# A change to a kernel

A Trainium2 kernel in raw Bass. Each change is traced through the code before it is run; then its result is given, and at the end why.

## The inputs

From the reference program:

~~~python
D_MODEL = 1024
BATCH = 1
SEQ = 256
DEPTH = 1
SB_HEADS = 8
SB_HEAD_DIM = 64
MLA_HEADS = 8
QK_NOPE_DIM = 64
QK_ROPE_DIM = 32
V_HEAD_DIM = 64
Q_LORA_RANK = 256
KV_LORA_RANK = 128
SB_WIDTH = SB_HEADS * SB_HEAD_DIM
MLA_WIDTH = MLA_HEADS * V_HEAD_DIM
D_MIX = SB_WIDTH + MLA_WIDTH
IN_COLS = 3 * SB_WIDTH + Q_LORA_RANK + KV_LORA_RANK + QK_ROPE_DIM
D_FF = 2816
CONV_WIDTH = 3
PLE_DIM = 256
Q_BLOCK = 128
ROPE_THETA = 10000.0
NORM_EPS = 1e-6
MAX_POS_OFFSET = 4096
CHUNK = 64
D_MIX_2 = D_MODEL
C_CONV = D_MIX_2 // 4
CONV_WIDTH_2 = 31
N_HEADS = 8
HEAD_DIM = 64
D_ATT = N_HEADS * HEAD_DIM
D_Q_LAT = 256
D_KV_LAT = 128
IDX_HEADS = 8
IDX_DIM = 64
TOPK_MAX = 256
C_POOL = D_MIX_2 // 4
POOL_WINDOWS = (2, 4, 8, 16)
POOL_GROUP = C_POOL // 4
N_GROUPS = 4
EXPERTS_PER_GROUP = 8
N_EXPERTS = N_GROUPS * EXPERTS_PER_GROUP
D_EXPERT = 512
MOE_BLOCK = 128
EPS = 1e-6
IN_SPLITS = (C_CONV, C_CONV, D_Q_LAT, D_KV_LAT, IDX_HEADS * IDX_DIM, IDX_DIM, IDX_HEADS, C_POOL)
def setup_inputs(seed=0):
    out = dict(first_inputs(seed))
    for name, value in second_inputs(seed + 1).items():
        if name != "x":
            out[name + "_2"] = value
    return out
def setup_inputs(seed=0):
    import zlib
    import numpy as np
    out = dict(_drawn_inputs(seed))
    spreads = {}
    factors = {'conv_b': 6.183,
     'g_ple_gate': 5.526,
     'b_ple_gate': 8.0,
     'norm1_g_2': 8.0,
     'conv_b_2': 52.749,
     'conv_ln_g_2': 8.0,
     'conv_ln_b_2': 50.986,
     'q_norm_g_2': 8.0,
     'kv_norm_g_2': 8.0,
     'w_uq_2': 3.159,
     'w_uk_2': 3.061,
     'pool_scale_2': 5.623,
     'norm2_g_2': 5.33,
     'router_g_b_2': 8.0,
     'router_e_b_2': 8.0}
    for name, (base, spread) in spreads.items():
        noise = np.random.default_rng([zlib.crc32(name.encode()), seed]).standard_normal(out[name].shape)
        drawn = base * np.exp(spread * noise) if base else spread * noise
        out[name] = __import__('jax').numpy.asarray(drawn.astype(out[name].dtype))
    for name, factor in factors.items():
        out[name] = (out[name] * factor).astype(out[name].dtype)
    return out
~~~

## The kernel

This version passes the check below. Parts that the changes do not touch are left out, as marked.

~~~python
import math
import itertools
import concourse.bass as bass
from concourse import mybir
from contextlib import ExitStack
import numpy as np
F32 = mybir.dt.float32
F32R = mybir.dt.float32r
I32 = mybir.dt.int32
ALU = mybir.AluOpType
ACT = mybir.ActivationFunctionType
AX = mybir.AxisListType
S = 256
# ... lines 14 to 16 left out
SLOT = 4096
EPS = 1e-6
BIG = 1e30
GONE = -3.4e38
OUTSIDE = -3.0e38
MAGIC = 12582912.0
C1 = 6.28125
# ... lines 24 to 30 stand in the diff
]
COL = {}
NCOLS = 0
# ... lines 34 to 40 stand in the diff
    CON[_n] = (NCON, _c)
    NCON += _c
STREAM = ([("win", 1), ("win", 3), ("win", 2), ("wqkv", 0)] + [("modw", j) for j in range(7)] + [("wo", 0), ("wo", 1), ("wup", 0), ("modw", 7)]
          + [("wup", j) for j in range(1, 11)] + [("wdown", j) for j in range(6)] + [("wple", 0), ("wgate", 0), ("wgate", 1)]
          + [("modw", j) for j in range(8, 12)] + [("win2", j) for j in range(4)] + [("wsm2", 0), ("wout2", 0), ("wout2", 1)]
          + [("exps", j) for j in (0, 1, 2, 4, 5, 10, 11, 12, 13, 14, 15, 16)] + [("exps", j) for j in range(19, 96)])
PLACE = dict(zip(STREAM, itertools.chain((1, 2, 3, 4, 5), itertools.cycle((0, 1, 2, 3, 6, 4, 5)))))
BEFORE = {x: y for i, x in enumerate(STREAM) for y in [z for z in STREAM[:i] if PLACE[z] == PLACE[x]][-1:]}
# ... lines 49 to 59 left out
    def then_inc(self, signal, *key):
        signal.value += signal.step
        signal.at[key[0] if len(key) == 1 else key] = signal.value
        if self.ins is not None:
            self.ins.then_inc(signal.sem, signal.step)
        return (signal.sem, signal.value)
# ... lines 66 to 69 left out
    def wait_ge(self, *marks):
        for mark in marks:
            if mark is None:
                continue
            sem, value = mark
            if value > self.passed.get(id(sem), 0):
                self.passed[id(sem)] = value
                if self.e is not None:
                    self.e.wait_ge(sem, value)
    def matmul(self, o, l, r, start, stop):
        return Issue(self.e and self.e.matmul(o, l, r, start=start, stop=stop, skip_group_check=True))
# ... lines 81 to 92 left out
    def tensor_scalar(self, o, a, s1, s2, op0, op1=None):
        if op1 is None:
            return Issue(self.e and self.e.tensor_scalar(o, a, s1, None, op0))
        return Issue(self.e and self.e.tensor_scalar(o, a, s1, s2, op0, op1))
# ... lines 97 to 100 left out
    def memset(self, o, v):
        return Issue(self.e and self.e.memset(o, v))
# ... lines 103 to 111 left out
    def dma_start(self, o, i):
        return Issue(self.e and self.e.dma_start(o, i))
def build(nc, A, out):
    with ExitStack() as ctx:
        def sb(name, shape, dt=F32):
            return ctx.enter_context(nc.sbuf_tensor(name, shape, dt))
        def sem(name):
            return ctx.enter_context(nc.semaphore(name))
        with nc.sbuf_tensor("ring_front", [128, 6 * SLOT], F32):
# ... lines 121 to 127 stand in the diff
        sq = sb("sq", [128, 2048])
        yT = sb("yT", [128, 2048])
        with nc.sbuf_tensor("fr", [128, 17408], F32R) as fr:
            pass
        ar = sb("ar", [128, 17408])
        cols = sb("cols", [128, NCOLS])
        con = sb("con", [128, NCON])
        flag = sb("flag", [128, 1], I32)
        rb = sb("rb", [128, 2, S])
        sd = sb("sd", [128, 2, S])
        misc = sb("misc", [128, 304])
        ps = ctx.enter_context(nc.psum_tensor("ps", [128, 8, 512], F32))
        made = {}
        def signals(name):
            made[name] = tuple(Signal(sem(f"{e}_{name}")) for e in ("pe", "act", "dve", "pool"))
            return made[name]
        pe_in, act_in, dve_in, pool_in = signals("in")
        pe_stick, act_stick, dve_stick, pool_stick = signals("stick")
        pe_lat, act_lat, dve_lat, pool_lat = signals("lat")
# ... lines 147 to 154 left out
        pe_conv, act_conv, dve_conv, pool_conv = signals("conv")
        pe_out2, act_out2, dve_out2, pool_out2 = signals("out2")
        pe_route, act_route, dve_route, pool_route = signals("route")
        pe_exp, act_exp, dve_exp, pool_exp = signals("exp")
# ... lines 159 to 165 stand in the diff
        over_in = [Signal(sem(f"over_ring{i}"), 16) for i in range(RING)]
        over_stored = Signal(sem("over_stored"), 16)
        def slot(name, j):
            i = PLACE[name, j]
            return ring[:, i * SLOT:(i + 1) * SLOT]
        def loaded(name, j, half=0):
            return ring_in[PLACE[name, j]][name, j, half]
        def col(name, k=0, n=1):
            o = COL[name][0] + k
            return cols[:, o:o + n]
# ... lines 176 to 178 left out
        def tile(buf, k, o=0):
            return buf[:, o + k * S:o + (k + 1) * S]
        def bank(b, lo=0, hi=512):
            return ps[:, b, lo:hi]
        def half(b, m):
            return ps[:, b, m * S:m * S + S]
# ... lines 185 to 194 left out
        ident, ntri, ones = cn("ident"), cn("ntri"), cn("ones")
# ... lines 196 to 198 left out
        qm, km, vm = 7680, 9728, 11776
# ... lines 200 to 202 left out
        oT, lat = hT, yT
        pos_i = ar[:, 15360:15360 + S].bitcast(I32)
        rx0 = ar[:, rxo:rxo + S]
        x_hi, x_lo = fr[:, qm:qm + 2048], fr_r[:, 0:2048]
        cm = yT[:, 1536:1920]
        cmv = by(cm, 128)[:, 0:3:2, :]
        rcol, silu_c, mod, small = misc[:, 4:6], misc[:, 8:16], misc[:, 256:304], misc[:, 16:48]
        R, R2, RS = slice(64, 96), slice(64, 128), slice(96, 128)
        OB = (6, 7)
        part_place = [fr[:, vm:vm + 1024], fr_r[:, 2048:3072], fr_r[:, 3072:4096], fr[:, wT:wT + 1024], fr[:, vS:vS + 1024],
                      fr[:, 15360:16384]]
# ... lines 214 to 220 stand in the diff
            return slot("win", j)[:, step * k:step * k + n], buf[:, 0:n], buf[:, 512:512 + n]
        OX, OW = (0, 2048), [4096, 5120] + [7680 + 1024 * k for k in range(6)]
        WO_ORDER = [(0, 0), (0, 1), (0, 2), (0, 3), (1, 0), (1, 1), (1, 2), (1, 3)] + [(n, k) for n in range(2) for k in range(4, 8)]
        def wo_part(n, k):
# ... lines 225 to 229 left out
        partial, fac, mt, dg = misc[:, 56:60], misc[:, 72:78], yT, rb[:, 0, :]
# ... lines 231 to 238 left out
        DOWN_ORDER = [(f, n) for f in range(20) for n in range(2)] + [(f, n) for n in range(2) for f in (20, 21)]
        def down_src(f, n):
            return slot("wdown", f // 4)[:, (f % 4) * 1024 + 512 * n:(f % 4) * 1024 + 512 * n + 512]
        pT, eT, brow = 0, 512, 2560
# ... lines 243 to 270 left out
        sums = ar[:, 768:1024]
# ... lines 272 to 301 left out
        rco = CON["rcount"][0]
# ... lines 303 to 332 left out
        def tensor(pe):
# ... lines 334 to 344 left out
            def mod_slot(j, *free):
                b = 4 if j // 4 else 5
                pe.wait_ge(loaded("modw", j), pool_mod["cond", j // 8], *free)
# ... lines 348 to 353 left out
            def mod_total(s, *free):
                pe.wait_ge(dve_mod["sum", s], *free)
                for c in range(4):
                    t = pe.matmul(ps[:, 5, 4 * c:4 * c + 4], ar[:, modp + 128 * c:modp + 128 * c + 128], ident[:, 0:128:32], True, True)
                t.then_inc(pe_mod, "total", s)
# ... lines 359 to 364 stand in the diff
                    t = pe.matmul(half(4 + m // 2, m % 2), ring[:, 512 * k + 128 * m:512 * k + 128 * m + 128], tile(hT, k),
                                  k == 0 and m % 2 == 0, k == 7)
# ... lines 367 to 374 stand in the diff
                    pe.wait_ge(act_in["hi", "k", k], dve_in["x_lo", k])
                    for p in range(3):
                        if p == 2:
                            pe.wait_ge(dve_in["lo", "k", k])
                        for m in group:
# ... lines 380 to 385 stand in the diff
                        t = pe.matmul(ps[:, 1, j:j + 1], rx0[:, 128 * j:128 * j + 128], ones[:, 0:1], True, True)
                    t.then_inc(pe_in, "rcol")
            def stick_scores(i, *free):
                b = 2 * (i % 2)
                pe.wait_ge(dve_in["q", i // 2], dve_in["k", i // 2], *free)
                for par in range(2):
                    rows = slice(64 * par, 64 * par + 64)
# ... lines 393 to 396 left out
            def stick_weights(i):
# ... lines 398 to 405 left out
                t.then_inc(pe_stick, "sums", i)
# ... lines 407 to 414 left out
            stick_scores(0, act_in["root"], dve_in["rcol"])
            stick_scores(1)
            pe.wait_ge(dve_in["q", 1])
            for k in range(8):
                _, wh, wl = part("lat", k)
                pe.wait_ge(act_lat["hi", "lat", k])
# ... lines 421 to 434 stand in the diff
                _, wh, wl = part("v", k)
                pe.wait_ge(act_lat["hi", "v", k])
                if k == 0:
                    pe.wait_ge(dve_lat["kr"], dve_in["k", 1])
                for p in range(3):
                    if p == 2:
                        pe.wait_ge(dve_lat["lo", "v", k])
                    for j in range(2):
                        x = (x_lo if p == 1 else x_hi)[:, S * k + 128 * j:S * k + 128 * j + 128]
                        t = pe.matmul(bank(7 - j), x, wl if p == 2 else wh, k == 0 and p == 0, k == 7 and p == 2)
                        if p == 2 and k == 7:
                            t.then_inc(pe_lat, "v7", j)
                if k < 7:
                    t.then_inc(pe_lat, "v", k)
                if k == 3:
# ... lines 450 to 452 left out
                    t.then_inc(pe_lat, "norm", 0)
                    pe.wait_ge(act_lat["sq", 1])
                    pe.matmul(half(5, 0), ones, tile(sq, 0, 1024), True, True).then_inc(pe_lat, "norm", 1)
# ... lines 456 to 460 left out
            for i in range(4):
                b = (4, 5, OB[1], OB[0])[i]
                pe.wait_ge(loaded("wqkv", 0), *((act_lat["root", 0], act_lat["root", 1]), (), (act_lat["v", 0],), (act_stick["o", 0],))[i])
# ... lines 464 to 468 left out
                t.then_inc(pe_lat, "qm", i)
# ... lines 470 to 472 left out
            for i in range(4):
                b = 4 + i % 2
                pe.wait_ge(dve_lat["kvn"], *(((act_lat["qm", i], dve_lat["qm", i]) if i < 2 else (act_lat["km", i - 2],))))
                pe.matmul(half(b, 0), slot("wqkv", 0)[:, KVU + 128 * i:KVU + 128 * i + 128], ar[:, kvn:kvn + S],
                          True, True).then_inc(pe_lat, "km", i)
            for j in range(2):
                pe.wait_ge(act_lat["km", 2 + j])
                pe.matmul(bank(4 + j), ar[:, kvn + 128 * j:kvn + 128 * j + 128], slot("wqkv", 0)[:, KVU + 512:KVU + 1024],
                          True, True).then_inc(pe_lat, "vm", j)
# ... lines 482 to 490 left out
            def mla_scores(i):
                pe.wait_ge(act_lat["qm", 3], dve_lat["qm", 3], act_lat["km", 3], pool_lat["kr"],
# ... lines 493 to 533 left out
            def out_products(j, n, ks):
                o = bank(2 * j + n)
                for k in ks:
                    _, wh, wl = wo_part(n, k)
# ... lines 538 to 577 left out
            for j in range(11):
                for k in range(8):
                    wh, wl = weight_place(8 * j + k)
# ... lines 581 to 593 left out
            def down(f, j, n):
                wh, wl = weight_place(DOWN_ORDER.index((f, n)))
# ... lines 596 to 618 left out
            def gate(j, n, k):
                _, wh, wl = gate_part(n, k)
# ... lines 621 to 864 left out
            for g in range(GROUPS):
                x0 = 1024 * (g % 2)
# ... lines 867 to 920 left out
            for i in range(5):
                lo, n = (256 * i, 256) if i < 3 else (768 + 128 * (i - 3), 128)
                pe.wait_ge(loaded("exps", 12 * END + 8 + i) if i < 3 else landed[f"half{i - 3}"]["all"],
                           dve_end["y", i - 2] if i > 1 else None)
                b = 2 + i % 2
                for k in range(4):
                    for q in range(4):
                        o = last_place(i) + column_place(i, q, k)
                        t = pe.matmul(ps[32 * q:32 * q + 32, b, 0:n], ar[:, aT + 128 * k + 32 * q:aT + 128 * k + 32 * q + 32],
                                      ring[:, o:o + n], k == 0, k == 3)
# ... lines 931 to 936 left out
                              False, True).then_inc(pe_end, "sum", j, i)
        def scalar(act):
            def row_root(o, i, dim):
# ... lines 940 to 946 stand in the diff
                act.activation(sq[:, 1024 * i:1024 * i + 1024], xT[:, 1024 * i:1024 * i + 1024], ACT.Square).then_inc(act_in, "sq", i)
                for k in range(4 * i, 4 * i + 4):
                    act.wait_ge(dve_in["h", k])
                    act.copy(tile(x_hi, k), tile(hT, k)).then_inc(act_in, "x_hi", k)
            act.wait_ge(landed["cols"]["all"])
            act.activation(silu_c, col("c", 0, 8), ACT.Silu).then_inc(act_mod, "silu")
            for k in range(6):
                if k == 5:
                    act.wait_ge(dve_in["pos"])
                rounded("k", k, act_in)
            act.wait_ge(pe_in["sums"])
            act.copy(sd[:, 0, :], half(0, 0)).then_inc(act_in, "sums")
            act.wait_ge(pe_in["total"], dve_in["eps"])
            row_root(sd[:, 0, :], half(0, 1), 32 * 1024).then_inc(act_in, "root")
            for i, dst in enumerate((sinT, cosT)):
                act.wait_ge(dve_in["angle", i])
                act.activation(ar[R2, dst:dst + S], ar[R2, dst:dst + S], ACT.Sin).then_inc(act_in, "table", i)
            act.tables("natural_log_exp_and_others")
            for k in range(6, 8):
                act.wait_ge(pe_in["k", k - 6, 0])
                rounded("k", k, act_in)
            for k in range(6):
                act.wait_ge(pe_in["k", k + 2, 0 if k < 5 else 2])
                rounded("lat", k, act_lat)
            def stick_logs(i):
# ... lines 972 to 976 left out
                act.wait_ge(t, pe_stick["sums", i - 2] if i > 1 else None)
                act.activation(l, a, ACT.Ln, bias=1.0).then_inc(act_stick, "ln", i)
            def stick_exp(i):
                act.wait_ge(pe_stick["sums", i], pe_stick["values", i - 2] if i > 1 else None)
# ... lines 981 to 988 left out
            for k in range(6, 8):
                act.wait_ge(pe_lat["lat", k - 6])
                rounded("lat", k, act_lat)
            for k in range(5):
                act.wait_ge(pe_lat["lat", k + 2])
                rounded("v", k, act_lat)
            act.wait_ge(dve_lat["lat"])
            act.activation(sq[:, 0:512], lat[:, 0:512], ACT.Square).then_inc(act_lat, "sq", 0)
            act.wait_ge(dve_lat["kvlat"])
            act.activation(sq[:, 1024:1280], lat[:, 512:768], ACT.Square).then_inc(act_lat, "sq", 1)
            stick_exp(0)
            stick_exp(1)
            for k in range(5, 8):
                act.wait_ge(pe_lat["v", k - 5])
                rounded("v", k, act_lat)
            for i, dim in enumerate((256, 128)):
                act.wait_ge(pe_lat["norm", i])
                row_root(sd[:, i, :], half(4 + i, 0), dim).then_inc(act_lat, "root", i)
            act.wait_ge(pe_lat["v7", 1], dve_in["rcol"])
# ... lines 1008 to 1012 left out
            def query_top(i):
                act.wait_ge(pe_lat["qm", i])
# ... lines 1015 to 1039 left out
            def out_rounded(n, k):
                src, hi, _ = wo_part(n, k)
# ... lines 1042 to 1048 left out
                act.copy(tile(fr, k, OX[0]), tile(hT, k)).then_inc(act_wo, "x_hi", k)
# ... lines 1050 to 1124 left out
                act.copy(tile(fr, k, XH), tile(yT, k)).then_inc(act_up, "x_hi", k)
# ... lines 1126 to 1165 left out
            def gate_rounded(n, k):
                src, hi, _ = gate_part(n, k)
# ... lines 1168 to 1266 left out
            def dsa_out(p):
                act.wait_ge(pe_soft["dsa", "values", 2 * p + 1], dve_conv["ckv"])
                act.copy(yT[:, 512 + 512 * p:1024 + 512 * p], bank(OB[p])).then_inc(act_out2, "at", p)
            shares("dsa", 0, dsa_s[0], 0.125)
            act.wait_ge(pe_out2["pool", 1])
            for c in range(2):
                act.copy(tile(yT, 6 + c), half(5, c), col("pool_scale", c)).then_inc(act_out2, "pool", c)
# ... lines 1274 to 1283 left out
            for k in range(8):
                act.wait_ge(dve_out2["x", k], pe_out2["squares", k - 4] if k > 3 else None)
                act.activation(tile(sq, k % 4), tile(xT, k), ACT.Square).then_inc(act_out2, "xsq", k)
            act.wait_ge(pe_out2["squares", 7], act_out2["at", 1], pool_conv["pm"], pool_conv["rwg"])
            act.copy(sums, half(ST, 0)).then_inc(act_route, "sums")
            act.wait_ge(pe_route["cols"])
            row_root(misc[:, 112:114], ps[:, ST, S:S + 2], 32 * 1024).then_inc(act_route, "root")
            act.wait_ge(dve_route["rh"], pe_out2["logits", 7])
            for n in (0, 2, 1, 3):
                act.wait_ge(pe_route["tokens", n])
                act.copy(yT[:, 512 * n:512 * n + 512], bank(TOKB[n]), misc[:, 114 + n // 2:115 + n // 2]).then_inc(act_route, "h", n)
# ... lines 1295 to 1331 left out
            act.wait_ge(dve_end["total"])
# ... lines 1333 to 1336 left out
                act.copy(o, o, whole[:, 4 + j:5 + j]).then_inc(act_end, "out", j)
        def vector(dve):
            def rest(signal, name, k, ready):
                src, hi, lo = part(name, k)
# ... lines 1341 to 1351 stand in the diff
            pf, kk = ar[R2, rt:rt + S], ar[R2, rt + S:rt + 2 * S]
            dve.wait_ge(landed["pos"]["all"])
            t = dve.tensor_copy(pf, pos_i[R2, :]).then_inc(dve_in, "pos")
            dve.wait_ge(t, landed["con"]["all"])
            t = dve.tensor_scalar(pf, pf, con[R2, CON["freq"][0]:CON["freq"][0] + 1], None, ALU.mult).then_inc(dve_in, "freq")
            for i, (add, dst) in enumerate(((0.0, sinT), (0.25, cosT))):
                o = ar[R2, dst:dst + S]
                dve.wait_ge(t)
                t = dve.tensor_scalar(kk, pf, 1.0 / (2 * math.pi), add, ALU.mult, ALU.add).then_inc(dve_in, "turns", i)
                dve.wait_ge(t)
                t = dve.tensor_scalar(kk, kk, MAGIC, MAGIC, ALU.add, ALU.subtract).then_inc(dve_in, "whole", i)
                dve.wait_ge(t)
                t = dve.scalar_tensor_tensor(o, kk, -C1, pf, ALU.mult, ALU.add).then_inc(dve_in, "less1", i)
                dve.wait_ge(t)
                t = dve.scalar_tensor_tensor(o, kk, -C2, o, ALU.mult, ALU.add).then_inc(dve_in, "less2", i)
                dve.wait_ge(t)
                t = dve.scalar_tensor_tensor(o, kk, -C3, o, ALU.mult, ALU.add).then_inc(dve_in, "less3", i)
                dve.wait_ge(t)
                t = dve.tensor_scalar(o, o, add * 2 * math.pi, 3.1415925, ALU.add, ALU.min).then_inc(dve_in, "below", i)
                dve.wait_ge(t)
                t = dve.tensor_scalar(o, o, -3.1415925, None, ALU.max).then_inc(dve_in, "angle", i)
            for k in range(6):
                rest(dve_in, "k", k, act_in["hi", "k", k])
            dve.wait_ge(act_in["root"])
            dve.reciprocal(rx0, sd[:, 0, :]).then_inc(dve_in, "rx")
            dve.wait_ge(pe_in["q", 7], dve_in["rx"])
            for j in range(2):
                o = ar[:, qT + 512 * j:qT + 512 * j + 512]
                dve.scalar_tensor_tensor(by(o, S), by(bank(4 + j), S), 0.125, wide(rx0, 2), ALU.mult, ALU.mult).then_inc(dve_in, "q", j)
            o = ar[R2, sinT:sinT + S]
            dve.wait_ge(act_in["table", 0])
            dve.tensor_scalar(o, o, con[R2, CON["sign"][0]:CON["sign"][0] + 1], None, ALU.mult).then_inc(dve_in, "sin")
# ... lines 1384 to 1387 left out
            dve.wait_ge(pe_in["rcol"])
            dve.tensor_scalar(rcol, ps[:, 1, 0:2], 1.0 / 128, None, ALU.mult).then_inc(dve_in, "rcol")
            for k in range(3, 5):
                rest(dve_lat, "lat", k, act_lat["hi", "lat", k])
            for j in range(2):
                o = ar[:, kT + 512 * j:kT + 512 * (j + 1)]
                dve.wait_ge(pe_in["k", 7, 2 * j])
                dve.tensor_tensor(by(o, S), by(bank(6 + j), S), wide(rx0, 2), ALU.mult).then_inc(dve_in, "k", j)
# ... lines 1396 to 1403 left out
            for k in range(6, 8):
                rest(dve_lat, "lat", k, act_lat["hi", "lat", k])
            for k in range(5):
                rest(dve_lat, "v", k, act_lat["hi", "v", k])
            dve.wait_ge(pe_lat["lat", 7])
            t = dve.tensor_tensor(by(lat[:, 0:512], S), by(bank(4), S), wide(rx0, 2), ALU.mult).then_inc(dve_lat, "lat")
# ... lines 1410 to 1416 stand in the diff
            t = dve.tensor_tensor(kr, kr, kr2, ALU.add).then_inc(dve_lat, "kr_sum")
            dve.wait_ge(t)
            dve.tensor_tensor(kr, kr, rx0[R, :], ALU.mult).then_inc(dve_lat, "kr_norm")
            for k in range(5, 8):
                rest(dve_lat, "v", k, act_lat["hi", "v", k])
            for i in range(2):
                dve.wait_ge(act_lat["root", i])
                dve.reciprocal(rb[:, i, :], sd[:, i, :]).then_inc(dve_lat, "r", i)
            dve.wait_ge(dve_lat["r", 0], landed["cols"]["all"])
            for k in range(2):
                dve.scalar_tensor_tensor(tile(ar, k, qn), tile(lat, k), col("g_q_lat", k), rb[:, 0, :], ALU.mult, ALU.mult).then_inc(dve_lat, "qn", k)
            dve.wait_ge(dve_lat["r", 1])
            dve.scalar_tensor_tensor(ar[:, kvn:kvn + S], lat[:, 512:768], col("g_kv_lat"), rb[:, 1, :], ALU.mult, ALU.mult).then_inc(dve_lat, "kvn")
# ... lines 1430 to 1432 left out
            x2 = by(ar[R, o:o + 512], S)
            cb = ar[R, cosT:cosT + S].rearrange("p (o t) -> p o t", o=1).broadcast_to([32, 2, S])
            sb_ = ar[RS, sinT:sinT + S].rearrange("p (o t) -> p o t", o=1).broadcast_to([32, 2, S])
            for i in range(4):
                b = (4, 5, OB[1], OB[0])[i]
                x1 = by(ar[R, qm + 512 * i:qm + 512 * i + 512], S)
                dve.wait_ge(pe_lat["qm", i])
                dve.tensor_tensor(x1, by(ps[R, b, :], S), cb, ALU.mult).then_inc(dve_lat, "q_cos", i)
                dve.wait_ge(dve_lat["qm", i - 1] if i else None)
                t = dve.tensor_tensor(x2, by(ps[RS, b, :], S), sb_, ALU.mult).then_inc(dve_lat, "q_sin", i)
                dve.wait_ge(t)
                dve.tensor_tensor(x1, x1, x2, ALU.add).then_inc(dve_lat, "qm", i)
            for j in range(2):
                dve.wait_ge(pe_lat["vm", j])
                dve.tensor_copy(ar[:, vm + 512 * j:vm + 512 * j + 512], bank(4 + j)).then_inc(dve_lat, "vm", j)
# ... lines 1448 to 1465 left out
            def mod_sum(s):
                dve.wait_ge(pe_mod["slot", 4 * s + 3], pe_mod["total", s - 1] if s else None)
                dve.tensor_copy(ar[:, modp:modp + 512], bank(4 if s else 5)).then_inc(dve_mod, "sum", s)
            def mod_total(s):
                turned = ps[:, 5, 0:16].rearrange("p (c q) -> p q c", q=4)
                o, mb = (x.rearrange("p (q c) -> p q c", c=4) for x in (mod[:, 16 * s:16 * s + 16], col("mod_b", 16 * s, 16)))
                dve.wait_ge(pe_mod["total", s])
# ... lines 1473 to 1477 left out
            def out_input(k):
                hi, lo = (tile(fr, k, o) for o in OX)
                dve.wait_ge(act_wo["x_hi", k])
                dve.tensor_tensor(lo, tile(hT, k), hi.bitcast(F32), ALU.subtract).then_inc(dve_wo, "x_lo", k)
            def group_factor(g):
                dve.wait_ge(act_wo["root", g])
                dve.reciprocal(rb[:, g, :], sd[:, g, :]).then_inc(dve_wo, "r", g)
            def group_norm(k):
                g = k // 4
                dve.wait_ge(dve_wo["r", g], act_stick["osq", 1] if g == 0 else act_wo["osq", 1])
                dve.scalar_tensor_tensor(tile(hT, k), tile(hT, k), col("g_grp", k), rb[:, g, :], ALU.mult, ALU.mult).then_inc(dve_wo, "norm", k)
# ... lines 1489 to 1553 left out
                    dve.scalar_tensor_tensor(tile(yT, k), tile(xT, k), col("g_pre_ffn", k), half(3, 0), ALU.mult, ALU.mult).then_inc(dve_up, "h", k)
# ... lines 1555 to 1730 left out
            dve.tensor_scalar(low, cn("iota"), -1000.0, None, ALU.add).then_inc(dve_route, "low")
# ... lines 1732 to 1808 left out
        def gpsimd(pool):
# ... lines 1810 to 1828 left out
            t = pool.tensor_copy(ar[R, km:km + 2048].rearrange("p (h t) -> p h t", t=S),
                                 ar[R, rt:rt + S].rearrange("p (o t) -> p o t", o=1).broadcast_to([32, 8, S])).then_inc(pool_lat, "kr")
# ... lines 1831 to 1868 left out
            t = pool.tensor_tensor(ut, ones, ntri, ALU.add).then_inc(pool_conv, "ut")
# ... lines 1870 to 1875 left out
            pool.wait_ge(t, loaded("wsm2", 0))
# ... lines 1877 to 1885 left out
            pool.wait_ge(t)
            t = pool.tensor_tensor(q8[:, :, 16:272], q4[:, :, 16:272], q4[:, :, 12:268], ALU.add).then_inc(pool_conv, "p8")
            pool.wait_ge(t)
# ... lines 1889 to 1895 stand in the diff
            pool.wait_ge(t)
            t = pool.tensor_tensor(pmv, pmv, puv[:, :, 16:272], ALU.subtract).then_inc(pool_conv, "pm")
            pool.wait_ge(t, dve_conv["gc"], dve_in2["glu"])
# ... lines 1899 to 1905 left out
        def used(name, j, half=1):
            if name == "exps":
                return (pe_exp["slot", j, half] if j % 12 < 8 else pe_exp["slot", j],)
            if name == "wup":
                return (pe_up[j, 7],)
            if name == "wdown":
                return (pe_down[4 * j + 3, 1] if j < 5 else pe_down[21, 1, 1],)
# ... lines 1913 to 1931 stand in the diff
                     ("wsm2", 0): 3104}.get((name, j), SLOT)
                if name == "exps" and j in (12, 13):
                    for h in range(2):
                        sp.wait_ge(*used(*BEFORE[name, j], h))
                        sp.dma_start(slot(name, j)[:, 2048 * h:2048 * h + 2048],
                                     A[name][j][:, 2048 * h:2048 * h + 2048]).then_inc(ring_in[PLACE[name, j]], name, j, h)
                    return
                if (name, j) == ("modw", 1):
# ... lines 1940 to 1945 stand in the diff
                sp.wait_ge(*free)
                for o in more[j]:
                    n = o.shape[1]
                    sp.dma_start(o, A["exps"][j][:, lo:lo + n]).then_inc(landed[name], "all")
                    lo += n
            for name, j in STREAM[:-1]:
                if (name, j) == ("wple", 0):
                    sp.wait_ge(pe_up[10, 7])
# ... lines 1954 to 1959 stand in the diff
                    more_load(7, "more7", pe_out2["pool", 1], pe_out2["rbias"], pe_soft["dsa", "values", 3], act_out2["at", 0], act_out2["at", 1],
                              dve_conv["tap", 30], pool_conv["pm"], pool_conv["rwg"], dve_out2["rbias"], act_out2["pool", 1])
                    for i in (8, 9, 6):
                        more_load(i, f"more{i}")
                elif (name, j) == ("exps", 16):
                    for i in (17, 18):
                        more_load(i, f"again{i}", *used("exps", i - 9))
            j = 12 * END + 11
            sp.wait_ge(*used(*BEFORE["exps", j]))
            for n in range(2):
                o = last_place(3 + n)
                sp.dma_start(ring[:, o:o + 2048], A["exps"][j][:, 2048 * n:2048 * n + 2048]).then_inc(landed[f"half{n}"], "all")
            for j in range(2):
                sp.wait_ge(act_end["out", j], dve_end["out", j])
                sp.dma_start(out[:, 1024 * j:1024 * j + 1024], sq[:, 1024 * j:1024 * j + 1024]).then_inc(stored, "out", j)
# ... lines 1975 to 1988 left out
        def over_sync(sp):
            for ex in range(NE):
                for s in range(12):
                    n = 12 * ex + s
                    sp.wait_ge(over_pe[("slot",) + divmod(n - RING, 12)] if n >= RING else None)
                    o = SLOT * (n % RING)
                    sp.dma_start(ring[:, o:o + SLOT], A["exps"][12 * (ex // 4) + s]).then_inc(over_in[n % RING], ex, s)
            for j in range(2):
                sp.wait_ge(over_dve["out", j, 0], over_dve["out", j, 1])
                sp.dma_start(out[:, 1024 * j:1024 * j + 1024], sq[:, 1024 * j:1024 * j + 1024]).then_inc(over_stored, "all")
        def over_tensor(pe):
# ... lines 2000 to 2008 left out
            for ex in range(NE):
                q = ex % 4
                pe.wait_ge(over_dve["row", ex], over_act["x", 3], over_dve["act", ex - 1, 3] if ex else None)
                pe.matmul(bank(3, 0, S), ones[0:32, :], over_row(ex), True, True).then_inc(over_pe, "wide", ex)
# ... lines 2013 to 2123 left out
        def _(e):
# ... lines 2125 to 2129 left out
        def _(e):
# ... lines 2131 to 2134 left out
        def _(e):
# ... lines 2136 to 2139 left out
        def _(e):
# ... lines 2141 to 2144 left out
        def _(e):
            gpsimd(Program(e))
def _feat(a):
    t, k = a.shape
    return np.ascontiguousarray(a.T.reshape(k // 128, 128, t).transpose(1, 0, 2).reshape(128, -1))
# ... lines 2150 to 2152 left out
def _slots(parts):
    out = np.zeros((len(parts), 128, SLOT), np.float32)
    for i, w in enumerate(parts):
        x = _rows(w).reshape(128, -1)
        out[i, :, :x.shape[1]] = x
    return out
def lay_out(I):
    L = {k: np.asarray(v) for k, v in I.items()}
    for k in L:
# ... lines 2162 to 2175 stand in the diff
        "g_post_ffn": c128(L["g_post_ffn"]), "g_ple_gate": c128(L["g_ple_gate"]), "b_ple_gate": c128(L["b_ple_gate"]),
        "g_post_ple": c128(L["g_post_ple"]), "c": c128(L["c_2"][0]), "mod_b": c128(L["mod_b_2"]),
        "norm1_g": c128(L["norm1_g_2"]),
        "conv_k2": np.concatenate([L["conv_k_2"][:, 128 * c:128 * c + 128].T for c in range(2)], 1),
        "conv_b2": c128(L["conv_b_2"]), "ln_g": c128(L["conv_ln_g_2"]), "ln_b": c128(L["conv_ln_b_2"]),
        "q_norm": c128(L["q_norm_g_2"]), "kv_norm": c128(L["kv_norm_g_2"]), "pool_scale": c128(L["pool_scale_2"]),
# ... lines 2182 to 2187 stand in the diff
    inv = (1.0 / (np.float64(10000.0) ** (np.arange(0, 32, 2) / 32.0))).astype(np.float32)
    n = np.arange(1, S + 1)
    rc = np.zeros((128, 512), np.float32)
    for c in range(2):
        for half in range(2):
            rc[64 * half:64 * half + 64, S * c:S * c + S] = 1.0 / np.minimum(n, (2, 4, 8, 16)[2 * c + half])
    consts = {
        "ident": np.eye(128), "ntri": -(j[:, None] >= j[None, :]).astype(np.float32), "ones": np.ones((128, 128)),
        "rcount": rc, "freq": inv[j % 16][:, None], "sign": np.where(j % 32 < 16, -1.0, 1.0)[:, None],
# ... lines 2197 to 2200 left out
    kr = w[:, 1920:1952]
# ... lines 2202 to 2258 left out
~~~

## The check

Each version is built for the chip and then run in the instruction-level simulator with its race detector on. The run must end, and the outputs must be finite and agree with the reference within bounds. A version can fail by a data race, a semaphore race, a deadlock, NaN or inf, wrong values, a read of memory that it has not written, or a refusal by the build. The simulator fills memory that was never written with NaN and refuses most reads of bytes that still belong to an earlier tile.

## Change 1, to the kernel above

~~~diff
--- before.py
+++ after.py
@@ -24,7 +24,7 @@
 C2 = float(np.float32(round((2 * math.pi - 6.28125) * 2 ** 21) / 2 ** 21))
 C3 = 2 * math.pi - C1 - C2
 COLS = [
-    ("g_pre_mix", 8), ("g_q_lat", 2), ("g_kv_lat", 1), ("g_grp", 8), ("g_post_mix", 8), ("g_pre_ffn", 8),
+    ("g_q_lat", 2), ("g_kv_lat", 1), ("g_grp", 8), ("g_post_mix", 8), ("g_pre_ffn", 8),
     ("conv_w", 132), ("conv_b", 44), ("g_post_ffn", 8), ("g_ple_gate", 8), ("b_ple_gate", 8), ("g_post_ple", 8),
     ("c", 8), ("mod_b", 48), ("norm1_g", 8), ("conv_k2", 62), ("conv_b2", 2), ("ln_g", 2), ("ln_b", 2),
     ("q_norm", 2), ("kv_norm", 1), ("pool_scale", 2), ("norm2_g", 8), ("final_g", 8), ("router_b", 36),
@@ -34,7 +34,7 @@
 for _n, _c in COLS:
     COL[_n] = (NCOLS, _c)
     NCOLS += _c
-CONSTS = [("ident", 128), ("ntri", 128), ("ones", 128), ("rcount", 512), ("freq", 1), ("sign", 1), ("rev", 16), ("iota", 32)]
+CONSTS = [("ident", 128), ("ntri", 128), ("ones", 128), ("freq", 1), ("sign", 1), ("rev", 16), ("iota", 32), ("rcount", 512)]
 CON = {}
 NCON = 0
 for _n, _c in CONSTS:
@@ -121,7 +121,8 @@
             with nc.sbuf_tensor("fr_r", [128, SLOT], F32R) as fr_r:
                 pass
         ring = sb("ring", [128, RING * SLOT])
-        xT = sb("xT", [128, 2048])
+        xg = sb("xg", [128, 8 + 2048])
+        g_pre_mix, xT = xg[:, 0:8], xg[:, 8:2056]
         with nc.sbuf_tensor("fr_h", [128, 2048], F32R) as fr_h:
             pass
         hT = sb("hT", [128, 2048])
@@ -159,7 +160,7 @@
         pe_end, act_end, dve_end, pool_end = signals("end")
         ring_in = [Signal(sem(f"ring{i}_in"), 16) for i in range(RING)]
         landed = {n: Signal(sem(f"{n}_in"), 16) for n in (
-            ["g", "x0", "x2", "x4", "w0", "w1", "w2", "w4", "w6", "cols", "con", "pos", "p", "brow"]
+            ["x0", "x2", "x4", "w0", "w1", "w2", "w4", "w6", "cols", "con", "rcount", "k4", "pos", "p", "brow"]
             + ["more3", "more6", "more7", "more8", "more9", "again17", "again18", "half0", "half1"])}
         stored = Signal(sem("stored"), 16)
         over_pe, over_act, over_dve = (Signal(sem(f"over_{e}")) for e in ("pe", "act", "dve"))
@@ -214,7 +215,7 @@
         part_at = {("k", k): (0, 1, 2, 3, 4, 5, 0, 1)[k] for k in range(8)}
         part_at.update({("lat", k): (2, 3, 4, 5, 0, 1, 2, 3)[k] for k in range(8)})
         part_at.update({("v", k): (4, 5, 0, 1, 2, 4, 5, 0)[k] for k in range(8)})
-        part_src = {"k": (1, 512, 512), "lat": (3, 448, 384), "v": (2, 512, 512)}
+        part_src = {"k": (1, 512, 512), "lat": (3, 448, 448), "v": (2, 512, 512)}
         def part(name, k):
             j, step, n = part_src[name]
             buf = part_place[part_at[name, k]]
@@ -359,6 +360,9 @@
             def three_products(o, wh, wl, xh, xl, p, start, stop):
                 pe_l, pe_r = (wl if p == 2 else wh), (xl if p == 1 else xh)
                 return pe.matmul(o, pe_l, pe_r, start, stop)
+            pe.wait_ge(dve_in["zeros"])
+            for _ in range(5):
+                pe.matmul(half(7, 0), yT[:, 0:128], yT[:, 0:256], True, True)
             for k in range(8):
                 pe.wait_ge(landed[("w0", "w1", "w2", "w2", "w4", "w4", "w6", "w6")[k]]["all"], dve_in["h", k])
                 for m in range(4):
@@ -367,8 +371,6 @@
                 t.then_inc(pe_in, "q", k)
             pe.wait_ge(landed["con"]["all"])
             column_sums(0, [(tile(sq, k), act_in["sq", k // 4]) for k in range(8)]).then_inc(pe_in, "sums")
-            pe.wait_ge(act_in["sums"])
-            pe.matmul(half(0, 1), ones, sd[:, 0, :], True, True).then_inc(pe_in, "total")
             for k in range(8):
                 _, wh, wl = part("k", k)
                 for group in ([range(4)] if k < 7 else [range(2), range(2, 4)]):
@@ -380,6 +382,9 @@
                             t = three_products(half(6 + m // 2, m % 2), wh[:, 128 * m:128 * m + 128], wl[:, 128 * m:128 * m + 128],
                                                tile(x_hi, k), tile(x_lo, k), p, k == 0 and p == 0 and m % 2 == 0, k == 7 and p == 2)
                     t.then_inc(pe_in, "k", k, group[0])
+                if k == 0:
+                    pe.wait_ge(act_in["sums"])
+                    pe.matmul(half(0, 1), ones, sd[:, 0, :], True, True).then_inc(pe_in, "total")
                 if k == 4:
                     pe.wait_ge(dve_in["rx"])
                     for j in range(2):
@@ -421,14 +426,12 @@
                 for p in range(3):
                     if p == 2:
                         pe.wait_ge(dve_lat["lo", "lat", k])
-                    for m, o in enumerate((half(4, 0), half(4, 1), half(5, 0))):
-                        t = three_products(o, wh[:, 128 * m:128 * m + 128], wl[:, 128 * m:128 * m + 128], tile(x_hi, k), tile(x_lo, k), p,
-                                           k == 0 and p == 0 and m % 2 == 0, k == 7 and p == 2)
+                    for m, o in enumerate((half(4, 0), half(4, 1), half(5, 0), half(6, 0))):
+                        c = slice(320, 448) if m == 3 else slice(128 * m, 128 * m + 128)
+                        pe.wait_ge(dve_in["k", 0])
+                        t = three_products(o, wh[:, c], wl[:, c], tile(x_hi, k), tile(x_lo, k), p,
+                                           k == 0 and p == 0 and m != 1, k == 7 and p == 2)
                 t.then_inc(pe_lat, "lat", k)
-            pe.wait_ge(loaded("win", 3), dve_in["k", 0])
-            for k in range(8):
-                t = pe.matmul(ps[R2, 6, 0:S], slot("win", 3)[:, 448 * k + 384:448 * k + 448], tile(hT, k), k == 0, k == 7)
-            t.then_inc(pe_lat, "kr")
             stick_weights(0)
             stick_weights(1)
             for k in range(8):
@@ -940,7 +943,7 @@
                 return act.activation(o, i, ACT.Sqrt, bias=eps, scale=1.0 / dim)
             def rounded(name, k, signal):
                 src, hi, _ = part(name, k)
-                act.wait_ge(loaded("win", part_src[name][0]))
+                act.wait_ge(landed["k4"]["all"] if name == "k" and k > 3 else loaded("win", part_src[name][0]))
                 act.copy(hi, src).then_inc(signal, "hi", name, k)
             for i in range(2):
                 act.wait_ge(*((landed["x0"]["all"], landed["x2"]["all"]) if i == 0 else (landed["x4"]["all"],)))
@@ -1341,11 +1344,11 @@
                 dve.wait_ge(ready)
                 dve.tensor_tensor(lo, src, hi.bitcast(F32), ALU.subtract).then_inc(signal, "lo", name, k)
             dve.memset(misc[:, 0:1], EPS).then_inc(dve_in, "eps")
-            dve.wait_ge(landed["g"]["all"])
+            dve.memset(yT[:, 0:256], 0.0).then_inc(dve_in, "zeros")
             for i in range(2):
                 for k in range(4 * i, 4 * i + 4):
                     dve.wait_ge(landed[("x0", "x0", "x2", "x2", "x4", "x4", "x4", "x4")[k]]["all"])
-                    dve.tensor_scalar(tile(hT, k), tile(xT, k), col("g_pre_mix", k), None, ALU.mult).then_inc(dve_in, "h", k)
+                    dve.tensor_scalar(tile(hT, k), tile(xT, k), g_pre_mix[:, k:k + 1], None, ALU.mult).then_inc(dve_in, "h", k)
                 for k in range(4 * i, 4 * i + 4):
                     dve.wait_ge(act_in["x_hi", k])
                     dve.tensor_tensor(tile(x_lo, k), tile(hT, k), tile(x_hi, k).bitcast(F32), ALU.subtract).then_inc(dve_in, "x_lo", k)
@@ -1410,7 +1413,7 @@
             dve.wait_ge(t)
             dve.tensor_tensor(lat[:, 512:768], half(5, 0), rx0, ALU.mult).then_inc(dve_lat, "kvlat")
             kr, kr2 = ar[R, rt:rt + S], ar[R, rt + S:rt + 2 * S]
-            dve.wait_ge(pe_lat["kr"], act_in["table", 1], dve_in["sin"])
+            dve.wait_ge(pe_lat["lat", 7], act_in["table", 1], dve_in["sin"])
             dve.tensor_tensor(kr, ps[R, 6, 0:S], ar[R, cosT:cosT + S], ALU.mult).then_inc(dve_lat, "kr_cos")
             t = dve.tensor_tensor(kr2, ps[RS, 6, 0:S], ar[RS, sinT:sinT + S], ALU.mult).then_inc(dve_lat, "kr")
             dve.wait_ge(t)
@@ -1889,7 +1892,7 @@
             t = pool.tensor_tensor(pview(p16, 1)[:, :, 16:272], q8[:, :, 16:272], q8[:, :, 8:264], ALU.add).then_inc(pool_conv, "p16")
             for lo, src, c in ((0, p2, 0), (64, p4, 0), (0, p8, 1), (64, p16, 1)):
                 o = CON["rcount"][0] + S * c
-                pool.wait_ge(t, landed["con"]["all"])
+                pool.wait_ge(t, landed["rcount"]["all"])
                 t = pool.tensor_tensor(ar[lo:lo + 64, pmx + S * c:pmx + S * c + S], ar[lo:lo + 64, src + 16:src + 272],
                                        con[lo:lo + 64, o:o + S], ALU.mult).then_inc(pool_conv, "mean", c)
             pmv = by(ar[:, pmx:pmx + 512], S)
@@ -1913,19 +1916,19 @@
             if name == "modw":
                 return (pe_mod["slot", j],)
             return {
-                ("win", 1): (pe_in["k", 7, 2],), ("win", 3): (pe_lat["kr"],), ("win", 2): (pe_lat["v7", 1],), ("wqkv", 0): (pe_lat["vm", 1],),
+                ("win", 1): (pe_in["k", 7, 2],), ("win", 3): (pe_lat["lat", 7],), ("win", 2): (pe_lat["v7", 1],), ("wqkv", 0): (pe_lat["vm", 1],),
                 ("wo", 0): (dve_wo["lo", 0, 7], pool_wo["lo", 0, 2]), ("wo", 1): (dve_wo["lo", 1, 6], pool_wo["lo", 1, 7]),
                 ("wple", 0): (pe_gate["e", 1, 1],), ("wgate", 0): (pool_gate["lo", 0, 7],),
                 ("wgate", 1): (dve_gate["lo", 1, 6], pool_gate["lo", 1, 7]), ("win2", 0): (pe_in2["glu"],), ("win2", 1): (pe_in2["qi", 1],),
                 ("win2", 2): (pe_conv["ckv"],), ("win2", 3): (pe_conv["pool"],), ("wsm2", 0): (pe_conv["vd", 1], pool_conv["rw"]),
                 ("wout2", 0): (pe_out2["tile", 3],), ("wout2", 1): (pe_out2["tile", 7],)}[name, j]
         def sync(sp):
-            for n, o, i in (("g", cols[:, 0:8], A["cols"][:, 0:8]), ("x0", xT[:, 0:512], A["xT"][:, 0:512]),
+            for n, o, i in (("x0", xg[:, 0:520], A["xg"][:, 0:520]),
                             ("w0", ring[:, 0:512], A["win"][0][:, 0:512]), ("w1", ring[:, 512:1024], A["win"][0][:, 512:1024]),
-                            ("x2", xT[:, 512:1024], A["xT"][:, 512:1024]), ("w2", ring[:, 1024:2048], A["win"][0][:, 1024:2048]),
-                            ("x4", xT[:, 1024:2048], A["xT"][:, 1024:2048]), ("w4", ring[:, 2048:3072], A["win"][0][:, 2048:3072]),
-                            ("w6", ring[:, 3072:4096], A["win"][0][:, 3072:4096]), ("cols", cols[:, 8:NCOLS], A["cols"][:, 8:NCOLS]),
-                            ("con", con[:, :], A["con"]), ("pos", pos_i, A["pos"])):
+                            ("x2", xg[:, 520:1032], A["xg"][:, 520:1032]), ("w2", ring[:, 1024:2048], A["win"][0][:, 1024:2048]),
+                            ("x4", xg[:, 1032:2056], A["xg"][:, 1032:2056]), ("w4", ring[:, 2048:3072], A["win"][0][:, 2048:3072]),
+                            ("w6", ring[:, 3072:4096], A["win"][0][:, 3072:4096]), ("cols", cols[:, :], A["cols"]),
+                            ("con", con[:, 0:rco], A["con"][:, 0:rco]), ("pos", pos_i, A["pos"])):
                 sp.dma_start(o, i).then_inc(landed[n], "all")
             def ring_load(name, j):
                 n = {("win", 3): 3584, ("wqkv", 0): 3072, ("wdown", 5): 2048, ("wple", 0): 2048, ("win2", 3): 2048,
@@ -1940,6 +1943,11 @@
                     sp.wait_ge(pe_in["q", 7])
                 elif (name, j) in BEFORE:
                     sp.wait_ge(*used(*BEFORE[name, j]))
+                if (name, j) == ("win", 1):
+                    n = 2048
+                    sp.dma_start(slot(name, j)[:, 0:n], A[name][j][:, 0:n]).then_inc(ring_in[PLACE[name, j]], name, j, 0)
+                    sp.dma_start(slot(name, j)[:, n:SLOT], A[name][j][:, n:SLOT]).then_inc(landed["k4"], "all")
+                    return
                 sp.dma_start(slot(name, j)[:, 0:n], A[name][j][:, 0:n]).then_inc(ring_in[PLACE[name, j]], name, j, 0)
             def more_load(j, name, *free):
                 lo = 0
@@ -1954,6 +1962,8 @@
                     sp.dma_start(ar[:, pT:pT + 512], A["pT"]).then_inc(landed["p"], "all")
                     sp.dma_start(ar[:, brow:brow + 1024], A["brow"]).then_inc(landed["brow"], "all")
                 ring_load(name, j)
+                if (name, j) == ("wqkv", 0):
+                    sp.dma_start(con[:, rco:rco + 512], A["con"][:, rco:rco + 512]).then_inc(landed["rcount"], "all")
                 if (name, j) == ("exps", 4):
                     more_load(3, "more3", pe_conv["qu", 1], dve_in2["glu"])
                 elif (name, j) == ("exps", 5):
@@ -2162,14 +2172,13 @@
         if L[k].ndim > 1 and L[k].shape[0] == 1 and k not in ("x", "p", "positions", "c_2"):
             L[k] = L[k][0]
     A = {}
-    A["xT"] = _feat(L["x"][0])
     A["pT"] = _feat(L["p"][0, 0])
     A["brow"] = np.ascontiguousarray(np.broadcast_to(L["b_ple_gate"].reshape(1, 1024), (128, 1024)))
     A["pos"] = np.ascontiguousarray(np.broadcast_to(L["positions"].astype(np.int32).reshape(1, S), (128, S)))
     def c128(v):
         return v.reshape(-1, 128).T
     parts = {
-        "g_pre_mix": c128(L["g_pre_mix"]), "g_q_lat": c128(L["g_q_lat"]), "g_kv_lat": c128(L["g_kv_lat"]),
+        "g_q_lat": c128(L["g_q_lat"]), "g_kv_lat": c128(L["g_kv_lat"]),
         "g_grp": np.concatenate([c128(L["g_grp_sb"]), c128(L["g_grp_mla"])], 1),
         "g_post_mix": c128(L["g_post_mix"]), "g_pre_ffn": c128(L["g_pre_ffn"]),
         "conv_w": np.concatenate([c128(L["conv_w"][i]) for i in range(3)], 1), "conv_b": c128(L["conv_b"]),
@@ -2182,6 +2191,7 @@
         "norm2_g": c128(L["norm2_g_2"]), "final_g": c128(L["final_g_2"]),
         "router_b": np.broadcast_to(np.concatenate([L["router_g_b_2"], L["router_e_b_2"].reshape(-1)])[None], (128, 36)),
     }
+    A["xg"] = np.ascontiguousarray(np.concatenate([c128(L["g_pre_mix"]), _feat(L["x"][0])], 1))
     A["cols"] = np.ascontiguousarray(np.concatenate([parts[n] for n, _ in COLS], 1))
     assert A["cols"].shape == (128, NCOLS)
     j = np.arange(128)
~~~

### Trace

1. Hunks, in order.
- COLS loses `g_pre_mix`, so every column of `cols` moves down by 8. CONSTS moves `rcount` to the end.
- `xT` becomes columns 8:2056 of a new `xg`; `g_pre_mix` is columns 0:8.
- `landed` loses "g" and gains "rcount" and "k4".
- `part_src["lat"]` copies 448 columns instead of 384.
- PE gains a wait on `dve_in["zeros"]` and five matmuls of `yT` into bank 7.
- The "total" matmul (bank 0) moves from before the k loop to after its trip k = 0.
- The "lat" loop gains a fourth product into `half(6, 0)`; the separate `kr` block and `pe_lat["kr"]` go.
- `rounded` waits on "k4" for k parts 4 to 7.
- DVE zeroes `yT[:, 0:256]` and scales with `g_pre_mix[:, k:k+1]`.
- DVE's kr rotation and `used("win", 3)` wait on `pe_lat["lat", 7]`.
- Pool waits on "rcount". SP reshapes the first loads, splits ("win", 1) and loads `rcount` after ("wqkv", 0).
- `lay_out` builds `A["xg"]` in place of `A["xT"]`.

2. Input tensor. `A["xg"]` is 8 + 2048 columns. The loads are 0:520 (g plus x 0:512), 520:1032 (x 512:1024) and 1032:2056 (x 1024:2048), which cover it without gap. DVE `h` for k = 0 and 1 waits "x0", which brings both g and x; k = 2 and 3 wait "x2"; k = 4 to 7 wait "x4", with g already in from trip 0. ACT's squares wait "x0" and "x2", then "x4". Space: `xg` adds 32 bytes per partition and `cols` gives 32 back. `fr_h` and `hT` are both allocated after `xg`, so they still share an address. `xT` is now an access pattern being sliced, as `rx0[:, 128 * j:...]` already is. The scalar is a [128, 1] fp32 operand in SBUF, legal on VectorE.

3. `cols`. It lands by one DMA into `cols[:, :]`, and `A["cols"]` is concatenated by name over COLS, so offsets and data move together. The printed early readers, `silu_c`, "qn" and "kvn", sit behind `landed["cols"]["all"]`. The only printed wait on "g" is the removed one.

4. `con`. New offsets: ident 0, ntri 128, ones 256, freq 384, sign 385, rev 386, iota 402, rcount 434; NCON is still 946. "con" lands 0:434 and "rcount" 434:946, disjoint. Does someone read rcount on the strength of "con"? The printed reader is Pool's mean loop, whose `o:o + S` for c = 0 and 1 is 434:690 and 690:946, after `landed["rcount"]["all"]`. `rco` is set before `sync` is defined. The line that concatenates `consts`, and the other users of `rco`, are left out; nothing printed contradicts the name lookup.

5. Warm-up. DVE writes `yT[:, 0:256]` and increments "zeros"; PE waits for it, then reads a 128-column stationary and a 256-column moving operand. Every byte is written. The output `half(7, 0)` is 256 fp32 inside bank 7. Could residue reach the k products? At k = 0, p = 0, m = 2 the start flag is true on bank 7, and the Trainium skill's PSUM page says such a matmul clears the bits of the whole bank and overwrites; m = 3 then finds clear bits and overwrites columns 256:512. `yT` is next written in the printed code as `lat`, after `pe_lat["lat", 7]`. The TensorE page says matmuls complete in program order, so the warm-up reads are finished by then.

6. Moved "total". New cycle? PE at k = 0 needs `act_in["hi", "k", 0]`, `dve_in["x_lo", 0]` and `dve_in["lo", "k", 0]`. ACT makes hi 0 to 5 before its wait on `pe_in["sums"]`, with only load waits and `dve_in["pos"]` on the way. DVE makes lo 0 to 5 before `act_in["root"]`. So trip 0 needs neither total nor root. PE then waits `act_in["sums"]`, which needs only `pe_in["sums"]`, issued before the loop; total follows, then root, then hi 6, which wants `pe_in["k", 0, 0]`, already passed. At k = 4 PE waits `dve_in["rx"]`, behind root, behind total of trip 0. No cycle.
The start flag clears bank 0's bits, but sums there is complete and ACT has read it. The running k groups are in banks 6 and 7.

7. Lat widths. Source is `slot("win", 3)[:, 448k:448k+448]`; k = 7 ends at 3584, the loaded length. Destinations are 0:448 and 512:960 of a 1024-wide place, so hi and lo do not touch. The k parts fill 0:512 and 512:1024 of the same places. Does the wider copy run over reads in flight? ACT's lat k waits `pe_in["k", k + 2, ...]`; place 2 (lat 0) was k = 2's and waits k 2; place 5 (lat 3) waits k 5; place 0 (lat 4) waits k 6; place 1 (lat 5) waits `pe_in["k", 7, 2]`. Lat 6 (place 2) waits `pe_lat["lat", 0]`. Each waits for the last user, whatever the width.

8. Fourth product. Columns 320:448 give 128 output rows; rows 64:96 are columns 384:416 and rows 96:128 are 416:448, the rows the old `ps[R2, 6, 0:S]` held. DVE reads `ps[R, 6, ...]` and `ps[RS, 6, ...]`, matching. Start flags at k = 0, p = 0: m = 0 clears bank 4, m = 1 relies on that, m = 2 clears bank 5, m = 3 clears bank 6. With m = 3 starting its own bank, no open group is cleared.
Precision: hi·hi, hi·lo and lo·hi, as for the other lat columns.

9. Bank 6 hazard. It holds k sums until DVE's `dve_in["k", 0]`, which reads `bank(6)`. PE waits for that mark in the loop, and already in `stick_scores(0)` through `dve_in["k", i // 2]`. Can DVE reach it? Before it come `pe_in["rcol"]` (issued at k = 4), lo of lat 3 and 4 (hi needs `pe_in["k", 5, 0]` and `["k", 6, 0]`), and `pe_in["k", 7, 0]`. None needs a lat product. `dve_in["k", 1]` reads bank 7 while PE fills bank 6: different banks.
After the loop, DVE waits `pe_lat["lat", 7]`, whose increment is on the last matmul, m = 3. PE's v products into banks 7 and 6 wait `dve_lat["kr"]`, the second bank 6 read; kr_cos precedes it on the DVE queue. The body of `stick_weights` is left out; it ran between the kr result and its read before as well.

10. Slot release. `used("win", 3)` is `pe_lat["lat", 7]`. PE no longer reads that slot directly. ACT and DVE reads of lat 7 precede it, since PE waited their hi and lo. The refill is ordered.

11. Split ("win", 1). The first DMA brings 0:2048, k parts 0 to 3 at 512 each, on `ring_in[1]`; the second brings 2048:4096, parts 4 to 7, on "k4". `rounded` picks k > 3. DVE's lo reads the same source after hi, so it is behind "k4" too. Each semaphore has one DMA in flight: the next `ring_in[1]` load waits `pe_in["k", 7, 2]`, which follows hi 7 and hence both halves. The early return skips no wait, as ("win", 1) has no predecessor in BEFORE.

12. SP order: rcount follows ("wqkv", 0) in place 4, which has no predecessor, so nothing blocks it ahead of Pool's use. Semaphores: one name out, two in.

13. Weighing. No certain or possible fault is found. Riskiest is the lat product into bank 6 while k sums leave it; `pe.wait_ge(dve_in["k", 0])` closes it, and `pe_lat["lat", 7]` with `dve_lat["kr"]` closes the read side. What remains is unseen users of `rco`, `g_pre_mix` or `pe_lat["kr"]`. The version is expected to pass.

Verdict before the run: it passes the check (chance of passing: 88 in 100).

### Result

The version passed the check.

## Why change 1 passed

A near version failed with a semaphore race:

~~~text
SemaphoreRace: Activation (I-11148) waits for semaphore $165 ring1_in >= 16, which can be met by SP (I-63) (incremented it to 16) and also by SP (I-64) (incremented it to 32): on hardware the wait may pass after either.
~~~

From that version to this one:

~~~diff
--- before.py
+++ after.py
@@ -161,5 +161,5 @@
         ring_in = [Signal(sem(f"ring{i}_in"), 16) for i in range(RING)]
         landed = {n: Signal(sem(f"{n}_in"), 16) for n in (
-            ["x0", "x2", "x4", "w0", "w1", "w2", "w4", "w6", "cols", "con", "rcount", "pos", "p", "brow"]
+            ["x0", "x2", "x4", "w0", "w1", "w2", "w4", "w6", "cols", "con", "rcount", "k4", "pos", "p", "brow"]
             + ["more3", "more6", "more7", "more8", "more9", "again17", "again18", "half0", "half1"])}
         stored = Signal(sem("stored"), 16)
@@ -944,5 +944,5 @@
             def rounded(name, k, signal):
                 src, hi, _ = part(name, k)
-                act.wait_ge(loaded("win", part_src[name][0], k // 4 if name == "k" else 0))
+                act.wait_ge(landed["k4"]["all"] if name == "k" and k > 3 else loaded("win", part_src[name][0]))
                 act.copy(hi, src).then_inc(signal, "hi", name, k)
             for i in range(2):
@@ -1934,8 +1934,7 @@
                 n = {("win", 3): 3584, ("wqkv", 0): 3072, ("wdown", 5): 2048, ("wple", 0): 2048, ("win2", 3): 2048,
                      ("wsm2", 0): 3104}.get((name, j), SLOT)
-                if (name, j) in (("win", 1), ("exps", 12), ("exps", 13)):
+                if name == "exps" and j in (12, 13):
                     for h in range(2):
-                        if name == "exps":
-                            sp.wait_ge(*used(*BEFORE[name, j], h))
+                        sp.wait_ge(*used(*BEFORE[name, j], h))
                         sp.dma_start(slot(name, j)[:, 2048 * h:2048 * h + 2048],
                                      A[name][j][:, 2048 * h:2048 * h + 2048]).then_inc(ring_in[PLACE[name, j]], name, j, h)
@@ -1945,4 +1944,9 @@
                 elif (name, j) in BEFORE:
                     sp.wait_ge(*used(*BEFORE[name, j]))
+                if (name, j) == ("win", 1):
+                    n = 2048
+                    sp.dma_start(slot(name, j)[:, 0:n], A[name][j][:, 0:n]).then_inc(ring_in[PLACE[name, j]], name, j, 0)
+                    sp.dma_start(slot(name, j)[:, n:SLOT], A[name][j][:, n:SLOT]).then_inc(landed["k4"], "all")
+                    return
                 sp.dma_start(slot(name, j)[:, 0:n], A[name][j][:, 0:n]).then_inc(ring_in[PLACE[name, j]], name, j, 0)
             def more_load(j, name, *free):
~~~

The change could most easily have broken at the split of ("win", 1). Two DMAs from SP now fill one ring slot, and SP does not wait for the first before it issues the second.

The line that keeps it right is `sp.dma_start(slot(name, j)[:, n:SLOT], A[name][j][:, n:SLOT]).then_inc(landed["k4"], "all")`. It gives the second half its own semaphore, so `ring1_in` reaching 16 can only mean that columns 0:2048 have landed. Its partner is the wait in `rounded`, `landed["k4"]["all"] if name == "k" and k > 3`.

The near version sent both halves to `ring_in[PLACE[name, j]]`, with PLACE 1, and waited by `k // 4`. The message shows the result: Activation waits for `ring1_in >= 16`, which SP (I-63) or SP (I-64) could meet. The halves are the first two loads on that semaphore, so I-63, which brought it to 16, and I-64, which brought it to 32, are the two halves.

The rule comes from the message, and the Trainium skill's DMA page supports it: with two DMAs in flight on one semaphore, the later one's early engine completions can fill the count before the earlier has landed. The split `exps` loads keep a shared semaphore; why that suffices rests partly on left-out lines.

On a chip. No chip run of this version is shown, and a pass in the simulator leaves that open.

The trace in hindsight. The forecast was right. Step 11 decided it: "Each semaphore has one DMA in flight" is the property that the near version lacked, and the next `ring_in[1]` load does wait for `pe_in["k", 7, 2]`. Step 13 ranked bank 6 as riskiest; that wait also holds, through `pe.wait_ge(dve_in["k", 0])`.

Step 12 holds: ("wqkv", 0) is fourth in STREAM and takes place 4, which no earlier entry takes, and the w loads write `ring[:, 0:4096]`, place 0. Step 6 is incomplete in "only load waits and `dve_in["pos"]` on the way": ACT also waits for `dve_in["h", k]` before hi 0, but that needs neither total nor root, so its conclusion stands. The widths in steps 2, 4 and 7 recount to 2056, 946 and 3584.

The pass settles in the simulator the doubts about unseen users of `rco`, `g_pre_mix` and `pe_lat["kr"]`. Steps 4 and 9 leaned on left-out lines and said so.

To carry over. When one load is split into two DMAs that may be in flight together, check that a wait for the first half cannot be met by the second: here, by a separate semaphore per half, with each reader waiting on the one that covers its columns.
